# A change to a kernel

A Trainium2 kernel in raw Bass. Each change is traced through the code before it is run; then its result is given, and at the end why.

## The inputs

From the reference program:

~~~python
D_MODEL = 1024
BATCH = 1
SEQ = 128
DEPTH = 1
DEC_BATCH = 1
DEC_SEQ = 1024
PAST_LEN = 256
GRID_W = 64
EPS = 1e-6
HG_HEADS = 4
HG_DK = 128
HG_DV = 128
HG_KW = HG_HEADS * HG_DK
HG_VW = HG_HEADS * HG_DV
HG_CHUNK = 32
LRU_W = D_MODEL // 2
LRU_BLOCKS = 8
LRU_BW = LRU_W // LRU_BLOCKS
CONV_W = 4
LRU_C = 8.0
PK_HEADS = 8
N_KEYS = 128
N_EXPERTS = N_KEYS * N_KEYS
PK_TOPK = 16
PK_DQ = 256
PK_DH = PK_DQ // 2
PK_TOKEN_BLOCK = 128
IN_SIZES = (HG_KW, HG_KW, HG_KW, HG_VW, HG_VW, LRU_W, LRU_W, D_MODEL, D_MODEL)
IN_W = sum(IN_SIZES)
IN_SPLITS = tuple(sum(IN_SIZES[:i + 1]) for i in range(len(IN_SIZES) - 1))
kernel_name = 'hybrid_hgrn2_rglru_peer_diffusion_step'
_drawn_inputs = setup_inputs
def setup_inputs(seed: int = 0) -> dict:
    key = jax.random.key(seed)
    ks = jax.random.split(key, 32)
    D = D_MODEL
    def nrm(k, shape, s):
        return jax.random.normal(k, shape, jnp.float32) * s
    a_c = jax.random.uniform(ks[18], (DEPTH, 2, LRU_W), jnp.float32, 0.9, 0.999)
    sig = a_c ** (1.0 / LRU_C)
    lru_lambda = jnp.log(sig) - jnp.log1p(-sig)
    return {
        'x_prompt': nrm(ks[0], (BATCH, SEQ, D), 1.0),
        'x_sample': nrm(ks[1], (DEC_BATCH, DEC_SEQ, D), 1.0),
        'state_hgrn': nrm(ks[2], (DEC_BATCH, DEPTH, 2, HG_HEADS, HG_DK, HG_DV), 0.5),
        'state_rglru': nrm(ks[3], (DEC_BATCH, DEPTH, 2, LRU_W), 0.5),
        'c': nrm(ks[4], (DEC_BATCH, D), 1.0),
        'c_ctx': nrm(ks[5], (D,), 1.0),
        'w_mod': nrm(ks[6], (DEPTH, D, 6 * D), 0.5 * D ** -0.5),
        'b_mod': nrm(ks[7], (DEPTH, 6 * D), 0.01),
        'norm1': 1.0 + nrm(ks[8], (DEPTH, D), 0.02),
        'w_in': nrm(ks[9], (DEPTH, D, IN_W), D ** -0.5),
        'hg_lb_logits': nrm(ks[10], (2, DEPTH + 1, HG_KW), 0.5),
        'hg_norm': 1.0 + nrm(ks[11], (DEPTH, HG_DV), 0.02),
        'lru_conv_w': nrm(ks[12], (DEPTH, CONV_W, LRU_W), CONV_W ** -0.5),
        'lru_conv_b': nrm(ks[13], (DEPTH, LRU_W), 0.01),
        'lru_w_r': nrm(ks[14], (DEPTH, 2, LRU_BLOCKS, LRU_BW, LRU_BW), LRU_BW ** -0.5),
        'lru_b_r': nrm(ks[15], (DEPTH, 2, LRU_W), 0.01),
        'lru_w_i': nrm(ks[16], (DEPTH, 2, LRU_BLOCKS, LRU_BW, LRU_BW), LRU_BW ** -0.5),
        'lru_b_i': nrm(ks[17], (DEPTH, 2, LRU_W), 0.01),
        'lru_lambda': lru_lambda,
        'w_branch_a': nrm(ks[19], (DEPTH, HG_VW, D), HG_VW ** -0.5),
        'w_branch_b': nrm(ks[20], (DEPTH, LRU_W, D), LRU_W ** -0.5),
        'w_out': nrm(ks[21], (DEPTH, D, D), D ** -0.5),
        'norm2': 1.0 + nrm(ks[22], (DEPTH, D), 0.02),
        'pk_w_q': nrm(ks[23], (DEPTH, D, PK_HEADS * PK_DQ), D ** -0.5),
        'pk_sub_keys': nrm(ks[24], (DEPTH, 2, PK_HEADS, N_KEYS, PK_DH), PK_DH ** -0.5),
        'pk_u': nrm(ks[25], (DEPTH, N_EXPERTS, D), D ** -0.5),
        'pk_v': nrm(ks[26], (DEPTH, N_EXPERTS, D), PK_HEADS ** -0.5),
        'norm_f': 1.0 + nrm(ks[27], (D,), 0.02),
    }
def setup_inputs(seed=0):
    import zlib
    import numpy as np
    out = dict(_drawn_inputs(seed))
    spreads = {}
    factors = {'state_hgrn': 25.897,
     'state_rglru': 3.644,
     'norm1': 3.446,
     'hg_norm': 8.0,
     'lru_b_r': 41.112,
     'lru_b_i': 31.492,
     'norm2': 23.061,
     'norm_f': 9.453,
     'lru_conv_b': 4.316}
    for name, (base, spread) in spreads.items():
        noise = np.random.default_rng([zlib.crc32(name.encode()), seed]).standard_normal(out[name].shape)
        drawn = base * np.exp(spread * noise) if base else spread * noise
        out[name] = __import__('jax').numpy.asarray(drawn.astype(out[name].dtype))
    for name, factor in factors.items():
        out[name] = (out[name] * factor).astype(out[name].dtype)
    return out
~~~

## The kernel

This version passes the check below. Parts that the changes do not touch are left out, as marked.

~~~python
from contextlib import ExitStack
import numpy as np
import concourse.bass as bass
from concourse import mybir
ALU = mybir.AluOpType
ACT = mybir.ActivationFunctionType
F32 = mybir.dt.float32
I32 = mybir.dt.int32
U32 = mybir.dt.uint32
AX_X = mybir.AxisListType.X
P = 128
D = 1024
KD = D // P
N_CTX = 128
N_LAT = 1024
T = N_CTX + N_LAT
TILES = T // P
NCH = 3
CH = T // NCH
# ... lines 20 to 22 left out
HEADS = 4
CHUNK = 32
# ... lines 25 to 29 left out
MOD1 = 2 * D // 512
# ... lines 31 to 41 left out
HALF = P // 2
EARLY = 3
TA = EARLY * P
PIECE = 2 * P
# ... lines 46 to 53 left out
A_HB = A_OA + HEADS * T
A_W = A_HB + HEADS * T
A_BUF = A_W + NB * D
XR_W = T + 8
A_S = A_BUF + 17 * T + XR_W
NS = 12
A_ATT = A_S + NS * P
A_KET = A_ATT + 4 * P
A_SM = A_KET + 4 * P
A_WRI = A_SM + T + CHUNK
# ... lines 64 to 66 left out
A_MG = A_BUF
A_WM = A_W
WM = 24 * P
A_SIG = A_MG + KD * T
A_WO = A_END - KD * D
A_MOD = A_SIG + 4 * CH
A_SMALL = A_MOD + 6 * D
assert A_MOD + KD * 512 + 4 * 512 == A_SMALL and A_SMALL + 512 <= A_WO
assert A_WM + 2 * WM <= A_BUF and TA + 3 * PIECE == T
WM_STRIPS = 8
assert WM == WM_STRIPS * TA
A_KEY = 16 * D
A_XB = KD * D
assert A_XB + 4 * D <= A_KEY and A_KEY + 16 * P <= A_W and 9 * D <= KD * T
# ... lines 81 to 103 left out
def build(nc, xT, x_tok, cT, w_mod, b_mod, n1T, w_in, par, wri, s0, w_mg, w_out, n2, nf, w_q, keys,
          uv, y_out, hg_out, lru_out, mod_d, x1_d):
    ctx = ExitStack()
    sb = lambda name, shape, dt=F32: nc.alloc_sbuf_tensor(name, shape, dt)
    sem = lambda name: nc.alloc_semaphore(name)
    AR = sb("arena", [P, A_END])
    ident = sb("ident", [P, P])
# ... lines 111 to 116 left out
    sh1 = sb("sh1", [P, KD, 2])
    w1 = sb("w1", [P, KD, 2])
    eps = sb("eps", [P, 1])
    pick = sb("pick", [P, 2, 2])
    pr = sb("pr", [P, HEADS, NPAR])
    ps_ = sb("ps_", [P, HEADS, 40])
# ... lines 123 to 125 left out
    PS = nc.alloc_psum_tensor("ps", [P, 8, 512], F32)
    hT = AR[:, A_HT:A_OA].rearrange("p (k t) -> p k t", k=KD)
    oA = AR[:, A_OA:A_HB].rearrange("p (k t) -> p k t", k=HEADS)
    hB = AR[:, A_HB:A_W].rearrange("p (k t) -> p k t", k=HEADS)
    W = AR[:, A_W:A_BUF].rearrange("p (b k c) -> p b k c", b=NB, k=KD)
    buf = lambda n: AR[:, A_BUF + n * T:A_BUF + (n + 1) * T]
    Q, SG, K, CUM = buf(0), [buf(1), buf(2)], [buf(3), buf(4)], buf(5)
    QD, KI, KE = [buf(6), buf(7)], [buf(8), buf(9)], [buf(10), buf(11)]
    V, XC, R, I = buf(12), buf(13), [buf(14), buf(15)], [buf(16), AR[:, A_BUF + 17 * T + 0:A_BUF + 17 * T + 0 + T]]
    XR = AR[:, A_BUF + 17 * T:A_BUF + 17 * T + XR_W]
    S = AR[:, A_S:A_ATT].rearrange("p (n v) -> p n v", n=NS)
    ATT = AR[:, A_ATT:A_KET].rearrange("p (d n t) -> p d n t", d=2, n=2)
    KET = AR[:, A_KET:A_SM].rearrange("p (n k) -> p n k", n=2)
    SM = AR[:, A_SM:A_WRI]
    WRI = AR[:, A_WRI:A_S0].rearrange("p (g c) -> p g c", g=4)
    S0 = AR[:, A_S0:A_SF].rearrange("p (d v) -> p d v", d=2)
    SF = AR[:, A_SF:A_SF + 2 * P].rearrange("p (d v) -> p d v", d=2)
    WMOD = AR[:, A_BUF:A_BUF + MOD1 * 4096].rearrange("p (n k c) -> p n k c", n=MOD1, k=KD)
    a_mrow = A_BUF + MOD1 * 4096
    MROW, BROW = AR[:, a_mrow:a_mrow + 2 * D], AR[0:2, a_mrow + 2 * D:a_mrow + 4 * D]
# ... lines 146 to 156 stand in the diff
    MACC = [[AR[:, A_MOD + 4096 + 4 * 512:A_MOD + 4096 + 5 * 512], WMOD2[u][:, 0]] for u in range(2)]
    BROW2 = [AR[0:2, A_MOD + 4096 + n * 512:A_MOD + 4096 + (n + 1) * 512] for n in range(2, 4)]
    Vt = V.rearrange("p (t v) -> p t v", t=TILES)
    ROOT = [CUM, SG[1]]
    s_c, s_ms = sem("consts_ready"), sem("consts_step")
    l_x, l_c, l_b, s_silu = [sem(f"l_x{n}") for n in range(KD // 2)], sem("l_c"), sem("l_b"), sem("silu_ready")
    l_mw, l_mw2 = [sem(f"l_mw{c}") for c in range(MOD1)], [sem(f"l_mw_late{u}") for u in range(2)]
    m_ready, m_evac, s_dv = sem("mod_ready"), sem("mod_evac"), sem("dve_chain")
    tanh_w = sem("tanh_written")
    t_ready, w1_ready = sem("modT_ready"), sem("w1_ready")
# ... lines 167 to 195 left out
    def z_of(h, b, n):
        return PS[:, (h * ZC + b * NCH + n) % 2, 0:CH]
    def turned(n):
        return PS[:, (3, 6, 7)[n], 0:CH]
    def share(j):
        return PS[:, 3 + j, 0:P]
    OUT = PS[:, 7, 0:P]
# ... lines 203 to 227 left out
    WMG = [AR[:, A_WM + n * WM:A_WM + (n + 1) * WM].rearrange("p (b c) -> p b c", c=P) for n in range(2)]
    SIG = [[AR[:, A_SIG + (2 * n + g) * CH:A_SIG + (2 * n + g + 1) * CH] for g in range(2)] for n in range(2)]
    WOA = AR[:, A_WO:A_WO + KD * D].rearrange("p (k c) -> p k c", k=KD)
    bw = lambda n: AR[:, A_W + n * D:A_W + (n + 1) * D]
    MIXT = [bw(3), bw(3), bw(4)]
    H2A = [bw(6), bw(3), bw(4)]
    bm = lambda n: AR[:, A_MOD + n * D:A_MOD + (n + 1) * D]
    N2A, W2A, SH2A = bm(0), [bm(1), bm(3), bm(3)], [bm(2), bm(4), bm(4)]
    XA, G1A = [bw(0), bm(5), bw(2)], [bw(4), bw(5), bw(5)]
    strips = AR[:, 0:A_W].rearrange("p (s t) -> p s t", s=16)
    WMB_IN = [strips[:, u * WM_STRIPS:(u + 1) * WM_STRIPS, 0:TA] for u in range(2)]
    WMB = lambda u, w: strips[:, u * WM_STRIPS + w // 3, (w % 3) * P:(w % 3 + 1) * P]
# ... lines 240 to 246 left out
    YA, ZA = MG[:, :, 0:P], MG[:, :, P:2 * P]
    WOB = AR[:, 0:KD * D].rearrange("p (k c) -> p k c", k=KD)
    xb = lambda n: AR[:, A_XB + n * D:A_XB + (n + 1) * D]
    XB, MIXB, G1B = [xb(0), xb(1)], xb(2), xb(3)
# ... lines 251 to 265 stand in the diff
    small = [A_SMALL]
    def sm(*shape, dt=F32):
        n = int(np.prod(shape))
        ap = AR[:, small[0]:small[0] + n]
        small[0] += n
        assert small[0] <= A_WO
# ... lines 272 to 276 left out
    st, warm = sm(8), orms[:, 0:1]
# ... lines 278 to 298 left out
    h2_st, l_h2, st_sc, l_sc = sem("h2_stored"), sem("l_h2"), [sem("score_st0"), sem("score_st1")], sem("l_scores")
    l_g2, l_nf = sem("l_g2"), sem("l_nf")
    l_xn, l_xe, l_y = sem("l_xn"), sem("l_xe"), sem("l_sum")
    n_sq, n_sd, h2_r, h2t_r, h2t_e = sem("n_square"), sem("n_sd"), sem("h2_ready"), sem("h2T_ready"), sem("h2T_evac")
# ... lines 303 to 310 left out
    e_sq, e_sd, y_r, y_st = (sem(x) for x in ("end_square", "end_sd", "y_ready", "y_stored"))
    it_r, hv_r = sem("iota_ready"), sem("half_identities_ready")
    PAIR_STEPS, FRONT_STEPS, END_STEPS = 16, 2, 4
    END_ORDER = (2, 1, 3, 0, 4, 5, 6, 7, 8)
# ... lines 315 to 339 left out
    def stage_b_sp(sp, ends_out):
        def mod_weights(j, ks=slice(0, KD)):
            sp.dma_start(WMOD2[j % 2][:, ks], w_mod[j + MOD1][:, ks]).then_inc(l_mw2[j % 2], 16)
        def mod_bias(j):
            u = j % 2
            sp.dma_start(BROW2[u], b_mod[:, (j + MOD1) * 512:(j + MOD1 + 1) * 512]).then_inc(l_mw2[u], 16)
        for ks in (slice(1, KD), slice(0, 1)):
            mod_weights(0, ks)
        ends_out(HEADS - 1)
        mod_bias(0)
        sp.wait_ge(hg_done, HEADS * NCH)
# ... lines 351 to 353 left out
        sp.wait_ge(st_out, 48 * HEADS)
        sp.dma_start(WOA, w_out).then_inc(l_wo, 16)
        for j in range(KD):
            u = j % 2
            if j + 2 < KD:
# ... lines 359 to 362 left out
                sp.wait_ge(m_ready, j + 1 + MOD1)
# ... lines 364 to 366 left out
            sp.wait_ge(m_evac, j + 1 + MOD1)
            sp.dma_start(mod_d[:, (j + MOD1) * 512:(j + MOD1 + 1) * 512], MROW2[u]).then_inc(md_out[u], 16)
# ... lines 369 to 386 left out
        sp.wait_ge(m_evac, MODC)
# ... lines 388 to 396 left out
        for t in range(1, EARLY):
            sp.wait_ge(x1_r, t + 1)
            sp.dma_start(x1_d[t], XA[t]).then_inc(x1_a[t], 16)
        sp.wait_ge(h2_r, EARLY)
        sp.dma_start(h2_d, H2A[2]).then_inc(h2_st, 16)
        staged = [n for n, (i, t) in enumerate(QUERY_ORDER) if t]
        def score_in(t, i):
            u = staged.index(query_number(i, t))
            sp.wait_ge(c_pair, (t * PAIRS + i - 1) * PAIR_STEPS + 2)
            sp.wait_ge(st_sc[u % 2], 16 * (u // 2 + 1))
# ... lines 407 to 428 left out
        sp.dma_start(H2[0], h2_d).then_inc(l_h2, 16)
# ... lines 430 to 445 left out
        for t in range(EARLY, TILES):
# ... lines 447 to 450 left out
            sp.dma_start(x1_d[t], XB[t % 2]).then_inc(x1_a[t % 2], 16)
            if t + 2 < TILES:
                sp.wait_ge(x1_a[t % 2], 16 * ((t - EARLY) // 2 + 2))
                sp.dma_start(XB[t % 2], x_tok[t + 2]).then_inc(l_xa[t % 2], 16)
# ... lines 455 to 483 stand in the diff
                finished(1)
            elif t == EARLY + 1:
# ... lines 486 to 491 stand in the diff
    def stage_b_pool(pool):
        pool.wait_ge(m_ready, MODC)
        nc.gpsimd.iota(iota, pattern=[[1, TOPK]], base=0, channel_multiplier=0,
                       allow_small_or_imprecise_dtypes=True).then_inc(it_r, 1)
        for t in range(TILES):
            for s in range(SLOTS):
# ... lines 498 to 502 left out
                elif n == 5:
                    pool.wait_ge(h2_r, EARLY)
# ... lines 505 to 515 left out
    def stage_b_pe(pe, finish_heads):
        SOURCES = ((hT, 0, KD), (hT, KD, KD), (oA, 2 * KD, HEADS), (hB, 2 * KD + HEADS, HEADS))
        def merge_early(j, sources=range(4)):
# ... lines 519 to 523 left out
            for g in sources:
# ... lines 525 to 527 left out
                if j == 0 and g == 0:
                    pe.wait_ge(s_r, HEADS * NSU)
                    pe.wait_ge(o_a, HEADS * TI)
                if j == 0 and g == 2:
                    pe.wait_ge(hg_done, HEADS * NCH)
                    pe.wait_ge(lru_done, HEADS + 1)
                if j == 1 and g == 0:
                    pe.wait_ge(z_free, HEADS * ZC)
                if g == 3 and j:
                    pe.wait_ge(m_evac, MOD1 + j)
                for k in range(nk):
                    mm = nc.tensor.matmul(PS[:, 4 * (1 - u) + g, 0:TA], WMG[u][:, w0 + k, :], act_in[:, k, 0:TA],
# ... lines 540 to 542 left out
            mm.then_inc(mg_ready, 1)
        def mod_block(j):
# ... lines 545 to 548 left out
            for c in range(2):
                mm = nc.tensor.matmul(PS[0:2, 4 * u + 3, :], pick[:, c, :], MACC[u][c],
                                      start=(c == 0), stop=(c == 1))
            mm.then_inc(m_ready, 1)
        def mix(t, n, ks=range(KD)):
            wo, bank = (WOA, 2 * (t % 2) + n) if t < EARLY else (WOB, 4 + 2 * (1 - t % 2) + n)
            if n == 0 and ks[0] == 0:
                if t == 0:
                    pe.wait_ge(l_wo, 16)
                    pe.wait_ge(mg_free, KD)
                    pe.wait_ge(m_evac, MODC - 1)
# ... lines 560 to 564 left out
            for k in ks:
                mm = nc.tensor.matmul(PS[:, bank, :], MG[:, k, t * P:(t + 1) * P], wo[:, k, n * 512:(n + 1) * 512],
                                      start=(k == 0), stop=(k == KD - 1))
            if n == 1 and ks[-1] == KD - 1:
                mm.then_inc(mix_r, 1)
        def front(t):
            pe.wait_ge(h2_r, t + 1)
            rows, banks = (H2A[t], (6, 7)) if t < EARLY else (H2[t % 2], (4, 7))
            if t == 0:
                pe.wait_ge(m_evac, MODC)
# ... lines 575 to 581 left out
            for k in range(KD):
                mm = nc.tensor.transpose(PS[:, banks[k // 4], (k % 4) * P:(k % 4 + 1) * P],
                                         rows[:, k * P:(k + 1) * P], ident[:])
            mm.then_inc(h2t_r, 1)
        def queries_early(n, half):
# ... lines 587 to 593 left out
            for c in range(2):
                for k in range(KD):
                    mm = nc.tensor.matmul(PS[:, 4, half * PIECE + c * P:half * PIECE + (c + 1) * P],
                                          WQP[buf][:, k, c], H2TA[t][:, k, :],
                                          start=(k == 0), stop=(k == KD - 1))
            if half == 1:
                mm.then_inc(q_r, 1)
        def queries(t, i, c):
# ... lines 602 to 607 left out
            for k in range(KD):
                mm = nc.tensor.matmul(PS[:, 4, c * P:(c + 1) * P], WQ[:, k, (i * 4 + c) * P:(i * 4 + c + 1) * P],
                                      H2T[:, k, :], start=(k == 0), stop=(k == KD - 1))
            if c == 3:
                mm.then_inc(q_r, 1)
        def score(n, i):
# ... lines 614 to 621 left out
            for c in range(4):
                key = KEYA(i * 4 + c) if n < PAIRS * EARLY else KEYS[:, (i * 4 + c) * P:(i * 4 + c + 1) * P]
                mm = nc.tensor.matmul(PS[:, 6, c * P:(c + 1) * P], QTS[:, c * P:(c + 1) * P], key,
                                      start=True, stop=True)
            mm.then_inc(sc_r, 1)
        def merge_late(n):
# ... lines 628 to 632 left out
            for g, (act_in, w0, nk) in enumerate(SOURCES):
# ... lines 634 to 640 left out
                mm = nc.tensor.matmul(PS[:, 4 + g, 0:CH], WMB(j % 2, m), act_in[:, k, sl],
                                      start=(k == 0), stop=(k == nk - 1))
            if m == 2 * KD - 1:
                mm.then_inc(mg_gates, 1)
            elif m == 23:
                mm.then_inc(mg_ready, 1)
        def products(t, g):
# ... lines 648 to 654 left out
            for n in range(2):
                for turned in range(GRP):
                    s = (n0 + turned) % RING
                    for r in range(2):
                        rows = slice(r * HALF, (r + 1) * HALF)
                        c = (r + turned) % 2
                        mm = nc.tensor.matmul(PS[c * HALF:(c + 1) * HALF, 2 * r + n, :], DG[rows, s, :],
                                              RG[s][rows, D + n * 512:D + (n + 1) * 512],
                                              start=(g == 0), stop=(g == GROUPS - 1))
            mm.then_inc(v_used, GRP)
# ... lines 665 to 708 left out
    def stage_b_act(act):
        A = nc.scalar.activation
        for j in range(KD):
            act.wait_ge(mg_ready, j + 1)
            for g in range(2):
                ins = A(SIG[j % 2][g], PS[:, 4 * (1 - j % 2) + g, 0:TA], ACT.Sigmoid)
            ins.then_inc(mg_sig, 1)
        A(warm, eps[:], ACT.Sqrt)
        def row_norm(t):
            if t < EARLY:
                act.wait_ge(x1_r, t + 1)
# ... lines 720 to 726 stand in the diff
        def rows_out(t):
            act.wait_ge(h2t_r, t + 1)
            banks = (6, 7) if t < EARLY else (4, 7)
            to = H2TA[t] if t < EARLY else H2T
            for n in range(2):
                cp = A(to[:, 4 * n:4 * n + 4, :], PS[:, banks[n], :].rearrange("p (k c) -> p k c", c=P), ACT.Copy)
            cp.then_inc(h2t_e, 1)
        def queries_out(n):
# ... lines 735 to 737 left out
            A(QTS, PS[:, 4, :], ACT.Copy).then_inc(q_e, 1)
        staged = [n for n, (i, t) in enumerate(QUERY_ORDER) if t]
        def scores_out(n):
            act.wait_ge(sc_r, n + 1)
            to = SCS
            if n in staged:
                u = staged.index(n)
                to = STG[u % 2]
                if u >= 2:
                    act.wait_ge(st_sc[u % 2], 16 * (u // 2))
# ... lines 748 to 756 left out
            A(to, PS[:, 6, :], ACT.Copy).then_inc(sc_e, 1)
            if n in staged:
                i, t = QUERY_ORDER[n]
                act.wait_ge(sc_e, n + 1)
                act.dma_start(sc_d[t, i], to).then_inc(st_sc[u % 2], 16)
        def gates(t, i):
            act.wait_ge(top_r, t * PAIRS + i + 1)
            A(BEST, BEST, ACT.Exp).then_inc(ge_r, 1)
        def merge_late(c):
# ... lines 766 to 773 stand in the diff
                ins = A(SIG[c % 2][g], PS[:, 4 + g, 0:CH], ACT.Sigmoid)
            ins.then_inc(mg_sig, 1)
        def turned_sums(t):
            act.wait_ge(v_used, (t + 1) * SLOTS)
# ... lines 778 to 781 left out
            else:
                z = in_strips(ZB)
                if t == 2:
                    act.wait_ge(c_rows, 1)
                else:
                    act.wait_ge(y_r, END_ORDER.index(t))
            for r in range(2):
                to, fro = slice(r * HALF, (r + 1) * HALF), slice((1 - r) * HALF, (2 - r) * HALF)
                A(z[to], PS[fro, 2 * r:2 * r + 2, :].rearrange("p b (x c) -> p (b x) c", c=P), ACT.Copy)\
                    .then_inc(acc_free, 1)
        def end(k):
            act.wait_ge(e_sq, k + 1)
            A(st[:, 3:4], st[:, 2:3], ACT.Sqrt, bias=eps[:], scale=1.0 / D).then_inc(e_sd, 1)
        row_norm(0)
        act.dma_start(x1_d[0], XA[0]).then_inc(x1_a[0], 16)
        for r in range(2):
            rows = slice(r * HALF, (r + 1) * HALF)
            A(halves[rows], ident[rows, rows], ACT.Copy).then_inc(hv_r, 1)
# ... lines 800 to 813 left out
        b, after = Between(), Between()
# ... lines 815 to 831 left out
        for k, t in enumerate(END_ORDER[:-1]):
# ... lines 833 to 843 left out
    def stage_b_dve(dve):
        v = nc.vector
        def mod_sums(j, ks=range(KD)):
            u = j % 2
            dve.wait_ge(l_mw2[u], 48 * (j // 2 + 1))
            for k in ks:
                if k:
                    dve.wait_ge(m_sum, j * KD + k)
                elif j:
                    dve.wait_ge(m_ready, MOD1 + j)
                for c in range(2):
# ... lines 855 to 859 left out
                    else:
                        ins = v.scalar_tensor_tensor(out=MACC[u][c], in0=WMOD2[u][:, k], scalar=cs[:, k, c:c + 1],
                                                     in1=MACC[u][c], op0=ALU.mult, op1=ALU.add)
                ins.then_inc(m_sum, 1)
        def merged(n, bank, j, sl, width):
            sig = SIG[n % 2]
            for g in range(2):
                ins = v.tensor_tensor(sig[g][:, 0:width], PS[:, bank + g, 0:width], sig[g][:, 0:width], ALU.mult)
            ins.then_inc(mg_ch, 1)
            dve.wait_ge(mg_ch, n + 1)
            v.tensor_tensor(MG[:, j, sl], sig[0][:, 0:width], sig[1][:, 0:width], ALU.add).then_inc(mg_free, 1)
        dve.wait_ge(hg_done, HEADS * NCH)
        for j in range(KD):
# ... lines 873 to 878 left out
            dve.wait_ge(m_ready, MOD1 + j + 1)
            if j >= 2:
                dve.wait_ge(md_out[u], 16 * (j // 2))
            v.tensor_tensor(MROW2[u], PS[0:2, 4 * u + 3, :], BROW2[u], ALU.add).then_inc(m_evac, 1)
# ... lines 883 to 887 left out
        def x1(t):
# ... lines 889 to 899 left out
            v.tensor_tensor(o, PS[:, bank:bank + 2, :].rearrange("p b c -> p (b c)"), g1, ALU.mult).then_inc(mix_f, 1)
            dve.wait_ge(mix_f, t + 1)
            v.tensor_tensor(x, o, x, ALU.add).then_inc(x1_r, 1)
        def rows_ready(w2, n2_):
            v.scalar_tensor_tensor(out=w2, in0=w2, scalar=1.0, in1=n2_, op0=ALU.add, op1=ALU.mult)
        def front(t):
            ch = Chain(dve, c_front, t * FRONT_STEPS)
            dve.wait_ge(n_sd, t + 1)
# ... lines 908 to 914 stand in the diff
            assert ch.n == FRONT_STEPS
        class Top16:
            lo, hi = slice(0, 8), slice(8, 16)
            def __init__(self, ch, n, vals, idx, src, work):
# ... lines 919 to 939 left out
        class Pair:
# ... lines 941 to 955 left out
            def candidates(self):
# ... lines 957 to 959 left out
                self.ch(v.tensor_tensor(cand, sv[:, :, 0, :].unsqueeze(3).to_broadcast(four),
                                        sv[:, :, 1, :].unsqueeze(2).to_broadcast(four), ALU.add), alone=True)
# ... lines 962 to 980 left out
            def experts(self):
                ch, at = self.ch, self.at
                for z in range(2):
                    ins = v.tensor_reduce(EE[:, z], oh[z], AX_X, ALU.add)
                ch(ins)
                v.scalar_tensor_tensor(out=EIDX[self.tn % 3][:, at], in0=EE[:, 0].rearrange("p a k -> p (a k)"),
                                       scalar=float(NKEYS), in1=EE[:, 1].rearrange("p a k -> p (a k)"),
                                       op0=ALU.mult, op1=ALU.add)
                dve.wait_ge(ge_r, self.m + 1)
                ch(v.tensor_reduce(st[:, 5:7], BEST, AX_X, ALU.add))
                ch(v.reciprocal(st[:, 5:7], st[:, 5:7]))
                v.tensor_tensor(GATE[self.tn % 3][:, at].rearrange("p (a k) -> p a k", a=2), BEST,
                                st[:, 5:7].unsqueeze(2).to_broadcast([P, 2, TOPK]), ALU.mult).then_inc(pair_done, 1)
                dve.wait_ge(pair_done, self.m + 1)
                assert ch.n == PAIR_STEPS, ch.n
# ... lines 996 to 1009 left out
        class End:
            def __init__(self, t):
                self.t, self.k = t, END_ORDER.index(t)
                self.ch = Chain(dve, c_end, self.k * END_STEPS)
                self.y, self.z = (YA, ZA) if t < 2 else (in_strips(Y), in_strips(ZB))
            def read_sums(self):
# ... lines 1016 to 1022 left out
                for r in range(2):
                    rows = slice(r * HALF, (r + 1) * HALF)
                    v.tensor_copy(self.y[rows], PS[rows, 2 * r:2 * r + 2, :].rearrange("p b (x c) -> p (b x) c", c=P))\
                        .then_inc(acc_free, 1)
            def add_sums(self):
                dve.wait_ge(acc_free, 4 * (self.t + 1))
                ins = v.tensor_tensor(self.y, self.y, self.z, ALU.add)
# ... lines 1030 to 1033 left out
            def scale(self):
                g2 = G2B
                if self.t < 2:
                    dve.wait_ge(l_y, 16 if self.t == 1 else 32)
                    self.ch.n += 1
                    v.nop().then_inc(c_end, 1)
                    if self.t == 0:
                        dve.wait_ge(l_g2, 32)
                        g2 = ZB
# ... lines 1043 to 1052 stand in the diff
                self.ch(v.reciprocal(st[:, 7:8], st[:, 3:4]))
                v.scalar_tensor_tensor(out=Y, in0=Y, scalar=st[:, 7:8], in1=NFB, op0=ALU.mult,
                                       op1=ALU.mult).then_inc(y_r, 1)
                assert self.ch.n == END_STEPS, self.ch.n
# ... lines 1057 to 1085 left out
        def late_rows():
            dve.wait_ge(l_rows, 96)
            v.scalar_tensor_tensor(out=W2B, in0=W2B, scalar=1.0, in1=ZB, op0=ALU.add, op1=ALU.mult).then_inc(c_rows, 1)
# ... lines 1089 to 1100 left out
        dve.wait_ge(h2_r, EARLY)
        for n in range(TILES * GROUPS):
            t = n // GROUPS
            h2 = (H2A[0], H2A[1], H2[0])[t] if t < EARLY else H2[t % 2]
            if n == 2 * GROUPS:
                dve.wait_ge(l_h2, 16)
            for s in range(n * GRP, (n + 1) * GRP):
                dve.wait_ge(gathered[s % RING], 16 * (s // RING + 1))
                u = RG[s % RING][:, 0:D]
                ins = v.tensor_tensor_reduce(u, u, h2, 1.0, 0.0, ALU.mult, ALU.add, PRE[:, s % RING:s % RING + 1])
# ... lines 1111 to 1117 left out
            step()
    block = ctx.enter_context(nc.Block())
    @block.sync
    def _(sp):
        sp.dma_start(cs[:], cT).then_inc(l_c, 16)
        sp.dma_start(n1[:], n1T).then_inc(l_c, 16)
        sp.dma_start(pr[:], par.rearrange("h p n -> p h n")).then_inc(l_par, 16)
        for k in range(0, KD, 2):
            sp.dma_start(hT[:, k:k + 2], xT[:, k:k + 2]).then_inc(l_x[k // 2], 16)
        sp.dma_start(BROW, b_mod[:, 0:2 * D]).then_inc(l_b, 16)
        for c in range(MOD1):
            sp.dma_start(WMOD[:, c], w_mod[c]).then_inc(l_mw[c], 16)
        def weights(h, b):
            sp.dma_start(W[:, b], w_in[h, b]).then_inc(l_w[b], 16)
        def gate_weights(h):
            for half in range(2):
                a = half * 64
# ... lines 1135 to 1149 left out
        for h in range(HEADS):
            last = h == HEADS - 1
# ... lines 1152 to 1167 left out
    def _(pool):
        ch = Chain(pool, s_ms)
        ch(nc.gpsimd.memset(ones[:], 1.0))
        ch(nc.gpsimd.affine_select(out=mask_f[:], in_=ones[:], compare_op=ALU.is_ge, fill=0.0, base=0,
                                   pattern=[[1, P]], channel_multiplier=-1))
        ch(nc.gpsimd.affine_select(out=mask_b[:], in_=ones[:], compare_op=ALU.is_ge, fill=0.0, base=0,
                                   pattern=[[-1, P]], channel_multiplier=1))
        ch(nc.gpsimd.affine_select(out=ident[:], in_=mask_f[:], compare_op=ALU.is_ge, fill=0.0, base=0,
                                   pattern=[[-1, P]], channel_multiplier=1))
        for m in (mask_f, mask_b):
            v = m[:].rearrange("p (c t) -> p c t", c=CPT)
            ch(nc.gpsimd.affine_select(out=v, in_=v, compare_op=ALU.is_ge, fill=0.0, base=0,
                                       pattern=[[-CHUNK, CPT], [0, CHUNK]], channel_multiplier=1))
            ch(nc.gpsimd.affine_select(out=v, in_=v, compare_op=ALU.is_ge, fill=0.0, base=CHUNK - 1,
                                       pattern=[[CHUNK, CPT], [0, CHUNK]], channel_multiplier=-1))
# ... lines 1183 to 1187 left out
        ch(nc.gpsimd.memset(AR[:, A_ATT:A_SM], 0.0))
        ch(nc.gpsimd.memset(AR[:, A_SM:A_WRI], 1.0))
        ch(nc.gpsimd.memset(SM.rearrange("p (n c) -> p n c", c=CHUNK)[:, :, 0:1], 0.0))
        nc.gpsimd.memset(AR[:, A_WRI:A_S0], 0.0).then_inc(s_c, 1)
        stage_b_pool(pool)
# ... lines 1193 to 1202 stand in the diff
            for k in range(KD):
                g = k % CPT
# ... lines 1205 to 1218 stand in the diff
                pe.wait_ge(on_r, h * NCH + n + 1)
                for u in range(CH // P):
                    t = n * (CH // P) + u
                    mm = nc.tensor.transpose(turned(n)[:, u * P:(u + 1) * P], K[0][:, t * P:(t + 1) * P], ident[:])
                mm.then_inc(nt_r, 1)
        for h in range(HEADS):
# ... lines 1225 to 1229 left out
            def project(b, n, ks=range(KD)):
# ... lines 1231 to 1235 left out
                if b == B_V:
                    for u in range(CH // P):
                        t = n * (CH // P) + u
                        for k in ks:
                            mm = nc.tensor.matmul(z[:, u * P:(u + 1) * P], hT[:, k, t * P:(t + 1) * P],
                                                  w[:, k, :], start=(k == 0), stop=(k == KD - 1))
                else:
                    for k in ks:
                        if h == 0 and b == B_FF:
                            pe.wait_ge(h_ready, n * KD + k + 1)
                        mm = nc.tensor.matmul(z, w[:, k, :], hT[:, k, n * CH:(n + 1) * CH],
                                              start=(k == 0), stop=(k == KD - 1))
                if ks[-1] == KD - 1:
                    mm.then_inc(z_ready, 1)
# ... lines 1250 to 1254 left out
            def lru_gates(it):
# ... lines 1256 to 1258 left out
                for swap in range(2):
                    g, n = divmod(2 * it + swap, NCH)
                    z = z_bank(B_GATES + g, n)
                    for a in range(2):
                        rows, to = half_of(a), half_of(a ^ swap)
                        mm = nc.tensor.matmul(z[to], WRI[rows, g, rows], XC[rows, n * CH:(n + 1) * CH],
                                              start=True, stop=True)
                    mm.then_inc(z_ready, 1)
# ... lines 1267 to 1272 left out
            def scores(it):
# ... lines 1274 to 1279 left out
                nc.tensor.transpose(PS[:, 2, 0:P], KE[d][:, sl], ident[:])
                nc.tensor.matmul(PS[:, 2, P:2 * P], KI[d][:, sl], QD[d][:, sl],
                                 start=True, stop=True).then_inc(ket_r, 1)
            def shares(it):
# ... lines 1284 to 1286 left out
                for j in range(CPT):
                    rows = slice(j * CHUNK, (j + 1) * CHUNK)
                    mm = nc.tensor.matmul(share(j), KET[rows, it % 2, 0:P], Vt[rows, tile_of(it), :],
                                          start=True, stop=True)
                mm.then_inc(ds_r, 1)
            def outputs(it):
# ... lines 1293 to 1297 left out
                for jj in range(CPT):
                    j = jj if d == 0 else CPT - 1 - jj
                    st, cnt = reads[it, jj]
                    if cnt is not None:
                        pe.wait_ge(s_r, h * NSU + cnt)
                    c = slice(tt * P + j * CHUNK, tt * P + (j + 1) * CHUNK)
                    mm = nc.tensor.matmul(OUT[j * CHUNK:(j + 1) * CHUNK], QD[d][:, c], st,
                                          start=False, stop=True)
                mm.then_inc(o_r, 1)
# ... lines 1307 to 1319 left out
        stage_b_pe(pe, lambda: turn_head(HEADS - 1))
    @block.scalar
    def _(act):
# ... lines 1323 to 1339 left out
        for n in range(NCH):
            act.wait_ge(ssq_r, n + 1)
            A(RS[:, n * CH:(n + 1) * CH], PS[:, 3 + n, 0:CH], ACT.Sqrt, bias=eps[:], scale=1.0 / D).then_inc(sd_r, 1)
        for c in range(MOD1):
            act.wait_ge(m_ready, c + 1)
            A(MROW[:, c * 512:(c + 1) * 512], PS[:, MOD_BANK[c], :], ACT.Copy).then_inc(m_evac, 1)
        act.wait_ge(h_ready, KD)
        act.wait_ge(s_c, 2)
        for h in range(HEADS):
# ... lines 1349 to 1383 left out
            def ket_out(it):
# ... lines 1385 to 1388 left out
                A(KET[:, it % 2, :], PS[:, 2, 0:2 * P], ACT.Copy).then_inc(ket_e, 1)
# ... lines 1390 to 1441 left out
    def _(dve):
        v = nc.vector
        ch = Chain(dve, s_dv)
# ... lines 1445 to 1448 left out
        v.tensor_tensor(ps_[:, :, 4:8].rearrange("p h (d l) -> p h d l", d=2), lg,
                        ps_[:, :, 0:2].unsqueeze(3).to_broadcast([P, HEADS, 2, 2]), ALU.subtract)
# ... lines 1451 to 1455 left out
        v.tensor_scalar(ps_[:, :, 18:20], ps_[:, :, 16:18], 1.0, None, ALU.add).then_inc(pa[2], 1)
        ch(v.tensor_tensor(ps_[:, :, 2:4], ex[:, :, :, 0], ex[:, :, :, 1], ALU.add))
        ch(v.reciprocal(ps_[:, :, 2:4], ps_[:, :, 2:4]))
        ch(v.tensor_tensor(ps_[:, :, 24:26], ex[:, :, :, 0], ps_[:, :, 2:4], ALU.mult))
        v.tensor_scalar(ps_[:, :, 26:28], ps_[:, :, 24:26], -1.0, 1.0, ALU.mult, ALU.add)
        ch(v.tensor_scalar(ps_[:, :, 22:24], ps_[:, :, 18:20], -1.0, None, ALU.add))
        ch(v.tensor_scalar(ps_[:, :, 28:30], ps_[:, :, 22:24], 0.0, None, ALU.is_equal))
        ch(v.tensor_tensor(ps_[:, :, 22:24], ps_[:, :, 22:24], ps_[:, :, 28:30], ALU.add))
        ch(v.reciprocal(ps_[:, :, 22:24], ps_[:, :, 22:24]))
        dve.wait_ge(pa[3], 1)
        ch(v.tensor_tensor(ps_[:, :, 20:22], ps_[:, :, 20:22], ps_[:, :, 28:30], ALU.add))
        ch(v.tensor_tensor(ps_[:, :, 20:22], ps_[:, :, 20:22], ps_[:, :, 22:24], ALU.mult))
        ch(v.tensor_tensor(ps_[:, :, 20:22], ps_[:, :, 20:22], ps_[:, :, 16:18], ALU.mult))
        ch(v.tensor_scalar(ps_[:, :, 30:32], lam, -1.0, 0.0, ALU.mult, ALU.max))
        ch(v.tensor_tensor(ps_[:, :, 20:22], ps_[:, :, 20:22], ps_[:, :, 30:32], ALU.add))
        v.tensor_scalar(ps_[:, :, 34:36], ps_[:, :, 20:22], LRU_C / 2, None, ALU.mult)
        v.tensor_scalar(ps_[:, :, 36:38], ps_[:, :, 20:22], -LRU_C, None, ALU.mult).then_inc(pa[4], 1)
        dve.wait_ge(s_c, 1)
        v.tensor_reduce(GSUM, ident[:].rearrange("p (g c) -> p c g", c=CHUNK)[:, 0:2, :], AX_X, ALU.add)
        for k in range(KD):
            dve.wait_ge(sq_r, k + 1)
            if k == 0:
                ins = v.tensor_copy(SS, SQ[0])
            else:
                dve.wait_ge(sq_a, k)
                ins = v.tensor_tensor(SS, SS, SQ[k % 2], ALU.add)
            ins.then_inc(sq_a, 1)
# ... lines 1483 to 1489 left out
            ch(ins)
        def modulated(n):
            for k in range(KD):
                for s, sl in ((0, slice(0, N_CTX)), (1, slice(N_CTX, CH))) if n == 0 else ((1, third(n)),):
# ... lines 1494 to 1508 stand in the diff
        normed(2)
        modulated(2)
        dve.wait_ge(s_c, 2)
        v.memset(ef[:], 0.0).then_inc(lru_done, 1)
        for h in range(HEADS):
            def forget(d):
                dve.wait_ge(z_free, h * ZC + NCH * ((B_FF, B_FB)[d] + 1))
                ch(v.tensor_scalar(SG[d], SG[d], ps_[:, h, 26 + d:27 + d], ps_[:, h, 24 + d:25 + d],
                                   ALU.mult, ALU.add))
                v.tensor_scalar(K[d], SG[d], -1.0, 1.0, ALU.mult, ALU.add).then_inc(f_r[d], 1)
            def sums(d):
# ... lines 1520 to 1522 left out
                if d == 0:
                    ins = v.tensor_tensor_scan(CUM, SM[:, 0:T], SG[0], 0.0, ALU.mult, ALU.add)
                else:
                    ins = v.tensor_tensor_scan(CUM[:, ::-1], SM[:, 1:T + 1][:, ::-1], SG[1][:, ::-1], 0.0,
                                               ALU.mult, ALU.add)
                ins.then_inc(cum_r[d], 1)
                dve.wait_ge(cum_r[d], h + 1)
                cv = CUM.rearrange("p (c t) -> p c t", t=CHUNK)
                e = CHUNK - 1 if d == 0 else 0
                v.tensor_tensor(KE[d].rearrange("p (c t) -> p c t", t=CHUNK),
                                cv[:, :, e:e + 1].to_broadcast([P, NCK, CHUNK]), cv,
# ... lines 1534 to 1551 left out
            for j in range(4):
                for a, o, n in ((0, 0, N_CTX), (N_CTX + 3, N_CTX, N_LAT)):
                    xs, xo = XR[:, a + j:a + j + n], XC[:, o:o + n]
                    cw = pr[:, h, P_CW + j:P_CW + j + 1]
                    if j == 0:
                        ins = v.tensor_scalar(xo, xs, cw, pr[:, h, P_CB:P_CB + 1], ALU.mult, ALU.add)
                    else:
                        ins = v.scalar_tensor_tensor(out=xo, in0=xs, scalar=cw, in1=xo, op0=ALU.mult,
                                                     op1=ALU.add)
# ... lines 1561 to 1565 left out
            def lru(it):
# ... lines 1567 to 1569 left out
                if part == 0:
                    dve.wait_ge(t2_r[d], h + 1)
                    v.tensor_tensor(I[d], I[d], XC, ALU.mult)
                    ch(v.scalar_tensor_tensor(out=ROOT[d], in0=R[d], scalar=1.0, in1=ROOT[d], op0=ALU.add,
# ... lines 1574 to 1576 left out
                else:
                    for a, n, first in ((0, N_CTX, 0.0), (N_CTX, N_LAT, pr[:, h, P_H0 + d:P_H0 + d + 1])):
# ... lines 1579 to 1581 left out
                        ins = v.tensor_tensor_scan(views[0], views[1], views[0], first, ALU.mult, ALU.add)
                    ch(ins)
            O = K[0]
            def out_of(it):
# ... lines 1586 to 1590 left out
                else:
                    v.tensor_tensor(o, OUT, o, ALU.add).then_inc(o_a, 1)
# ... lines 1593 to 1595 left out
            for it in range(TI):
# ... lines 1597 to 1603 left out
                for jj in range(CPT):
# ... lines 1605 to 1607 left out
                    st, cnt = reads[it, jj]
# ... lines 1609 to 1612 left out
                    ins = v.scalar_tensor_tensor(out=to, in0=st, scalar=dec[:, d, c:c + 1],
                                                 in1=share(j), op0=ALU.mult, op1=ALU.add)
# ... lines 1615 to 1693 left out
~~~

## The check

Each version is built for the chip and then run in the instruction-level simulator with its race detector on. The run must end, and the outputs must be finite and agree with the reference within bounds. A version can fail by a data race, a semaphore race, a deadlock, NaN or inf, wrong values, a read of memory that it has not written, or a refusal by the build. The simulator fills memory that was never written with NaN and refuses most reads of bytes that still belong to an earlier tile.

## Change 1, to the kernel above

~~~diff
--- before.py
+++ after.py
@@ -146,11 +146,12 @@
     a_cs = a_mrow + 4 * D
     CSP = AR[:, a_cs:a_cs + KD * CHUNK].rearrange("p (k c) -> p k c", c=CHUNK)
     GSUM = AR[:, a_cs + KD * CHUNK:a_cs + KD * CHUNK + 2]
+    BT = AR[:, a_cs + KD * CHUNK + 2:a_cs + KD * CHUNK + 2 + 4 * KD].rearrange("p (s k c) -> p s k c", s=2, c=2)
     a_sq = A_OA
     SQ = [AR[:, a_sq + n * T:a_sq + (n + 1) * T] for n in range(2)]
     RS, SS = (AR[:, a_sq + n * T:a_sq + (n + 1) * T] for n in (2, 3))
     MOD_BANK = (0, 1, 6, 7)
-    assert a_cs + KD * CHUNK + 2 <= A_ATT and 4 <= HEADS
+    assert a_cs + KD * CHUNK + 2 + 4 * KD <= A_ATT and 4 <= HEADS
     MG = AR[:, A_MG:A_SIG].rearrange("p (k t) -> p k t", k=KD)
     WMOD2 = [AR[:, A_MOD:A_MOD + 4096].rearrange("p (k c) -> p k c", k=KD), MG[:, :, TA:TA + 512]]
     MROW2 = [AR[0:2, A_MOD + 4096 + n * 512:A_MOD + 4096 + (n + 1) * 512] for n in range(2)]
@@ -251,15 +252,17 @@
     WQ = AR[:, 0:A_KEY].rearrange("p (k c) -> p k c", k=KD)
     KEYS = AR[:, A_KEY:A_KEY + 16 * P]
     st2 = lambda n: AR[:, A_MG + n * D:A_MG + (n + 1) * D]
-    XN, XE, H2T_, W2B, SH2B, G2B, NFB, Y, ZB = [st2(n) for n in range(9)]
+    X_A, X_B, H2T_, W2B, SH2B, G2B, NFB, Y, ZB = [st2(n) for n in range(9)]
+    XR3 = [X_A, X_B, AR[:, A_SIG:A_SIG + D]]
+    x_home = lambda t: XR3[t % EARLY] if t >= EARLY or t == 0 else XR3[2]
     H2T = H2T_.rearrange("p (k t) -> p k t", k=KD)
     H2 = [bw(6), bw(3)]
     RG = [AR[:, A_WO + n * 2 * D:A_WO + (n + 1) * 2 * D] for n in range(4)]
     RG += [AR[:, A_MOD + n * 2 * D:A_MOD + (n + 1) * 2 * D] for n in range(3)] + [AR[:, A_W + 4 * D:A_W + 6 * D]]
     SC_, CD_ = bw(0), bw(1)
     DG = bw(2)[:, 0:RING * HALF].rearrange("p (s c) -> p s c", s=RING)
-    QTS = AR[:, A_SIG + 512:A_SIG + 1024]
-    STG = [bw(2)[:, 512:1024], AR[:, A_SIG + 1024:A_SIG + 1536]]
+    QTS = AR[:, A_SIG + 1024:A_SIG + 1536]
+    STG = [bw(2)[:, 512:1024], AR[:, A_SIG + 512:A_SIG + 1024]]
     SCS, SCW = SC_[:, 0:512], SC_[:, 512:1024]
     CAND, CANDW = CD_[:, 0:512], CD_[:, 512:1024]
     OH = [CD_[:, 0:512], CD_[:, 512:1024]]
@@ -455,29 +458,30 @@
         for u in range(2):
             sp.wait_ge(x1_a[u], 16 * ((TILES - EARLY) // 2 + 1))
         sp.wait_ge(sum_st, 32)
-        sp.dma_start(XN, x1_d[EARLY]).then_inc(l_xn, 16)
+        sp.dma_start(x_home(EARLY), x1_d[EARLY]).then_inc(l_xn, 16)
         sp.dma_start(W2B, row(mod_d[1, 4 * D:5 * D])).then_inc(l_rows, 16)
         sp.dma_start(ZB, row(n2)).then_inc(l_rows, 16)
         sp.dma_start(SH2B, row(mod_d[1, 3 * D:4 * D])).then_inc(l_rows, 16)
         for n in range(4):
             sp.dma_start(WQ[:, 2 * n:2 * n + 2, :], w_q[:, 2 * n:2 * n + 2, :]).then_inc(l_wq, 16)
-        sp.dma_start(XE, x1_d[END_ORDER[0]]).then_inc(l_xe, 16)
+        sp.dma_start(x_home(END_ORDER[0]), x1_d[END_ORDER[0]]).then_inc(l_xe, 16)
         sp.dma_start(G2B, row(mod_d[1, 5 * D:6 * D])).then_inc(l_g2, 16)
         sp.dma_start(NFB, row(nf)).then_inc(l_nf, 16)
         sp.wait_ge(h2_r, EARLY + 1)
-        sp.dma_start(XN, x1_d[EARLY + 1]).then_inc(l_xn, 16)
+        sp.dma_start(x_home(EARLY + 1), x1_d[EARLY + 1]).then_inc(l_xn, 16)
         def finished(k):
             sp.wait_ge(y_r, k + 1)
             sp.dma_start(y_out[END_ORDER[k]], Y).then_inc(y_st, 16)
-            if k + 1 < TILES:
-                sp.dma_start(XE, x1_d[END_ORDER[k + 1]]).then_inc(l_xe, 16)
+            if k + 1 < TILES and END_ORDER[k + 1] < EARLY:
+                early = END_ORDER[k + 1]
+                sp.dma_start(x_home(early), x1_d[early]).then_inc(l_xe, 16)
+        def residual_in(t):
+            sp.wait_ge(h2_r, t)
+            sp.dma_start(x_home(t), x1_d[t]).then_inc(l_xn, 16)
         def sum_in(k):
             sp.wait_ge(y_st, 16 * k)
             sp.dma_start(Y, sum_d[END_ORDER[k]]).then_inc(l_y, 16)
         for t in range(EARLY, TILES):
-            if t + 2 < TILES:
-                sp.wait_ge(h2_r, t + 2)
-                sp.dma_start(XN, x1_d[t + 2]).then_inc(l_xn, 16)
             finished(END_ORDER.index(t - 1))
             if t == EARLY:
                 sum_in(1)
@@ -486,6 +490,8 @@
                 sp.dma_start(ZB, row(mod_d[0, 5 * D:6 * D])).then_inc(l_g2, 16)
                 sum_in(3)
                 finished(3)
+            if t + 2 < TILES:
+                residual_in(t + 2)
         finished(TILES - 1)
         sp.wait_ge(y_st, 16 * TILES)
         sp.wait_ge(st_out, 48 * HEADS)
@@ -720,7 +726,7 @@
                 x, junk = XA[t], H2A[t]
             else:
                 act.wait_ge(l_xn, 16 * (t - EARLY + 1))
-                x, junk = XN, H2T_
+                x, junk = x_home(t), H2T_
             A(junk, x, ACT.Square, accum_out=st[:, 0:1]).then_inc(n_sq, 1)
             act.wait_ge(n_sq, t + 1)
             A(st[:, 1:2], st[:, 0:1], ACT.Sqrt, bias=eps[:], scale=1.0 / D).then_inc(n_sd, 1)
@@ -766,8 +772,7 @@
             act.wait_ge(mg_gates, c + 1)
             if c < 2:
                 act.wait_ge(sc_r, len(QUERY_ORDER))
-                if c:
-                    act.wait_ge(st_sc[1], 16 * 4)
+                act.wait_ge(st_sc[1], 16 * 4)
             else:
                 act.wait_ge(mg_free, KD + c - 1)
             for g in range(2):
@@ -908,7 +913,7 @@
             if t < EARLY:
                 x, w2, sh2, h2 = XA[t], W2A[t], SH2A[t], H2A[t]
             else:
-                x, w2, sh2, h2 = XN, W2B, SH2B, H2[t % 2]
+                x, w2, sh2, h2 = x_home(t), W2B, SH2B, H2[t % 2]
             ch(v.reciprocal(st[:, 4:5], st[:, 1:2]))
             ch(v.scalar_tensor_tensor(out=h2, in0=x, scalar=st[:, 4:5], in1=w2, op0=ALU.mult, op1=ALU.mult))
             v.tensor_tensor(h2, h2, sh2, ALU.add).then_inc(h2_r, 1)
@@ -1043,10 +1048,11 @@
                 dve.wait_ge(l_g2, 16)
                 self.ch(v.tensor_tensor(Y, Y, g2, ALU.mult))
             def residual(self):
-                dve.wait_ge(l_xe, 16 * (self.k + 1))
-                self.ch(v.tensor_tensor(Y, Y, XE, ALU.add))
+                if self.t < EARLY:
+                    dve.wait_ge(l_xe, 16 * (EARLY - self.t))
+                self.ch(v.tensor_tensor(Y, Y, x_home(self.t), ALU.add))
             def square(self):
-                v.tensor_tensor_reduce(XE, Y, Y, 1.0, 0.0, ALU.mult, ALU.add, st[:, 2:3]).then_inc(e_sq, 1)
+                v.tensor_tensor_reduce(x_home(self.t), Y, Y, 1.0, 0.0, ALU.mult, ALU.add, st[:, 2:3]).then_inc(e_sq, 1)
             def norm(self):
                 dve.wait_ge(e_sd, self.k + 1)
                 dve.wait_ge(l_nf, 16)
@@ -1193,10 +1199,20 @@
     @block.tensor
     def _(pe):
         pe.wait_ge(s_c, 1)
+        pe.wait_ge(l_b, 16)
+        for n in range(2 * KD):
+            mm = nc.tensor.transpose(PS[:, 2, 2 * n:2 * n + 2], BROW[:, n * P:(n + 1) * P], ident[0:2, 0:2])
+        mm.then_inc(t_ready, 1)
         pe.wait_ge(sq_a, KD)
         for n in range(NCH):
             nc.tensor.matmul(PS[:, 3 + n, 0:CH], ones[:], SS[:, n * CH:(n + 1) * CH],
                              start=True, stop=True).then_inc(ssq_r, 1)
+        def turn_rows(c):
+            pe.wait_ge(m_evac, c + 1)
+            for n in range(4 * c, 4 * c + 4):
+                mm = nc.tensor.matmul(PS[:, 2, 64 + 2 * n:66 + 2 * n], MROW[:, n * P:(n + 1) * P], GSUM,
+                                      start=True, stop=True)
+            return mm
         pe.wait_ge(s_silu, 1)
         for c in range(MOD1):
             pe.wait_ge(l_mw[c], 16)
@@ -1205,14 +1221,9 @@
                 mm = nc.tensor.matmul(PS[g * CHUNK:(g + 1) * CHUNK, MOD_BANK[c], :], CSP[:, k, :], WMOD[:, c, k, :],
                                       start=(k < CPT), stop=(k >= KD - CPT))
             mm.then_inc(m_ready, 1)
-        pe.wait_ge(l_b, 16)
-        for n in range(2 * KD):
-            if n % 4 == 0:
-                pe.wait_ge(m_evac, n // 4 + 1)
-            nc.tensor.matmul(PS[:, 2, 2 * n:2 * n + 2], BROW[:, n * P:(n + 1) * P], ident[0:2, 0:2],
-                             start=True, stop=False)
-            mm = nc.tensor.matmul(PS[:, 2, 2 * n:2 * n + 2], MROW[:, n * P:(n + 1) * P], GSUM,
-                                  start=False, stop=True)
+            if c:
+                turn_rows(c - 1)
+        mm = turn_rows(MOD1 - 1)
         mm.then_inc(t_ready, 1)
         def turn_head(h):
             for n in range(NCH):
@@ -1494,15 +1505,17 @@
                     ins = v.tensor_scalar(hT[:, k, sl], hT[:, k, sl], w1[:, k, s:s + 1], sh1[:, k, s:s + 1],
                                           ALU.mult, ALU.add)
                 ins.then_inc(h_ready, 1)
+        dve.wait_ge(t_ready, 1)
+        ch(v.tensor_copy(BT, PS[:, 2, 0:4 * KD].rearrange("p (s k c) -> p s k c", s=2, c=2)))
         roots(0)
         normed(0)
         roots(1)
         normed(1)
         roots(2)
-        dve.wait_ge(t_ready, 1)
-        mt = PS[:, 2, 0:4 * KD].rearrange("p (s k c) -> p s k c", s=2, c=2)
-        v.tensor_copy(sh1[:], mt[:, 0])
-        ch(v.tensor_scalar(w1[:], mt[:, 1], 1.0, None, ALU.add))
+        dve.wait_ge(t_ready, 2)
+        mt = PS[:, 2, 64:64 + 4 * KD].rearrange("p (s k c) -> p s k c", s=2, c=2)
+        v.tensor_tensor(sh1[:], mt[:, 0], BT[:, 0], ALU.add)
+        ch(v.scalar_tensor_tensor(out=w1[:], in0=mt[:, 1], scalar=1.0, in1=BT[:, 1], op0=ALU.add, op1=ALU.add))
         ch(v.tensor_tensor(w1[:], w1[:], n1[:].unsqueeze(2).to_broadcast([P, KD, 2]), ALU.mult))
         modulated(0)
         modulated(1)
~~~

### Trace

1. The hunks in order.
- 146: new `BT`, 32 fp32 columns after `GSUM`; the assert grows by 32.
- 251: `XN`, `XE` become `X_A`, `X_B`; a third home `XR3[2]` at `A_SIG:A_SIG+1024`; `x_home(t)`; `QTS` and `STG[1]` swap places.
- 455, 486: SP loads go to `x_home`; `l_xe` loads only for early tiles; `residual_in(t+2)` moves to the end of the trip.
- 720, 908, 1043: ACT `row_norm`, DVE `front` and `End` use `x_home`; the `l_xe` wait becomes `16*(EARLY-t)`.
- 766: `st_sc[1]` is waited on for c=0 too.
- 1193, 1205: PE transposes `BROW` into bank 2 columns 0:32; `turn_rows` writes bank 2 columns 64:96 inside the `c` loop; `t_ready` gets two increments.
- 1494: DVE copies bank 2 columns 0:32 into `BT`, later adds it to columns 64:96.

2. Bank 2, PE side. The 16 transposes write `PS[:, 2, 2n:2n+2]`, columns 0 to 31, on 128 partitions, and the last one raises `t_ready` to 1. MOD1 = 2048/512 = 4. Trip c=0 writes bank 0 only. Trip c=1 writes bank 1, then `turn_rows(0)` writes columns 64 to 71 of bank 2. Trips c=2 and c=3 add columns 72 to 87, and `turn_rows(3)` adds 88 to 95 and raises `t_ready` to 2. The operands are legal: `BROW` slice [2,128], `ident[0:2, 0:2]`, fp32 output [128,2] in PSUM. Each `turn_rows` matmul is `start=True, stop=True` on its own columns. By the Trainium skill, PSUM — Partial Sum Buffer, a first matmul clears bits and not data, so columns 0:32 keep their values.

3. Bank 2, DVE side. `dve.wait_ge(t_ready, 1)` precedes `tensor_copy(BT, PS[:, 2, 0:32])`, so the read follows the transposes. Question: is this read ordered against the `turn_rows(0)` write into the same bank? The same page states that a PE write and a DVE read in one bank and quadrant collide even at disjoint columns. Both accesses span all four quadrants, so an order is required.

4. The waits PE passes between the transposes and `turn_rows(0)`:
- `sq_a >= KD`: DVE raises it in the `for k in range(KD)` loop at line 1474, which stands before the new copy on DVE.
- `s_silu`, `l_mw[c]`: the silu result and the DMAs. `s_silu` is named for an early step, and its increment is not printed.
- `m_evac >= 1`: ACT's copy of bank 0, after `m_ready >= 1`. Before it, ACT runs the three Sqrt activations behind `ssq_r`, which PE raises.

So `turn_rows(0)` depends on PE, ACT and DVE work up to the eighth `sq_a`. The copy signals only through `ch(...)`, that is `s_dv`, and no printed PE or ACT line waits on `s_dv`. ACT lines 1323 to 1339 are left out, but they come before the Sqrt that DVE's `roots` need, and the diff does not touch them. The printed ACT lines 1340 to 1345 wait on no DVE semaphore. No chain runs from the copy to `turn_rows(0)`, and the reverse order exists only through `t_ready >= 2`, which DVE waits on after the copy. The read of bank 2 columns 0:32 and the writes to columns 64:96 are therefore unordered.

5. Can they overlap in time? The copy is free to issue right after the last `sq_a` add. `turn_rows(0)` needs three `ssq` matmuls, two blocks of mod matmuls and an ACT copy. The copy will usually finish first, but this is timing and no semaphore enforces it. The pair stays a PSUM bank conflict with nothing ordering it, present on the first microseconds of every run.

6. The rest of the preamble. ACT's copy c reads `MOD_BANK[c]` in (0,1,6,7) while PE writes another bank, and `turn_rows(c)` reads `MROW` after `m_evac >= c+1`. PE raises `m_ready` c+1 before it waits on `m_evac` c, so no cycle forms. `t_ready` is raised twice by PE, and matmuls complete in order, so values 1 and 2 are unambiguous. The sums are `mt[:,0]+BT[:,0]` and `(mt[:,1]+1)+BT[:,1]`, the same quantities as before, each with one PSUM input. `BT` is written by the copy, and the chain wait protects its later read.

7. Homes by number. `x_home`: 0→X_A, 1→XR3[2], 2→XR3[2], 3→X_A, 4→X_B, 5→XR3[2], 6→X_A, 7→X_B, 8→XR3[2]. `END_ORDER` is (2,1,3,0,4,5,6,7,8). SP first loads tile 3 into X_A, tile 2 into XR3[2], tile 4 into X_B.
- Trip t=3: `finished(0)` waits `y_r >= 1` and loads tile 1 into XR3[2]. The printed `finished(1)` waits `y_r >= 2`, so End(1) is done; then `residual_in(5)` loads XR3[2].
- Trip t=4: `finished(2)` waits `y_r >= 3` (End(3) done with X_A) and loads tile 0 into X_A. `finished(3)` waits `y_r >= 4`; then tile 6 enters X_A.
- Trip t=5: `finished(4)` (End(4)), then tile 7 into X_B.
- Trip t=6: `finished(5)` (End(5)), then tile 8 into XR3[2].

Every reuse follows the `y_r` of the previous holder, which DVE raises after `e_sd`, itself after `square`.

8. Semaphore counts. `l_xe` is raised for tiles 2, 1, 0, and the waits are 16, 32, 48 for t = 2, 1, 0. Each load is issued after the previous tile's End, so only one is in flight. `l_xn`: tile t loads after `h2_r >= t`, which follows the ACT wait on tile t−1's load; the waits 16·(t−2) match. Late tiles need no wait in `residual`, since `front(t)` on DVE followed `n_sd`.

9. Deadlock? The load of tile 5 now waits for End(2) and End(1), and the load of tile 6 for End(3) and End(0). If DVE placed `front(5)` before End(1), the queues would lock. The DVE and ACT schedules (lines 815 to 843, 1057 to 1100) are left out, so this is not decided.

10. The SIG region. CH = 384, so `SIG[0]` covers 0:768 and `SIG[1]` covers 768:1536. `STG[1]` at 512:1024 now overlaps both, and the `st_sc[1]` wait at c=0 covers that. `QTS` at 1024:1536 lies in `SIG[1]` behind `sc_r`. XR3[2] at 0:1024 is loaded after the `x1_a` waits for tiles 3 to 8, which follow the late merges through `mix` and `x1_r`. Late `queries_out` uses `QTS`, outside XR3[2]. No overlap is left open on the printed lines.

11. Weighing. The earliest fault is the unordered pair in bank 2: the DVE copy into `BT` against the matmuls of `turn_rows(0)`, structural on every schedule. The possible deadlock in step 9 comes much later and rests on unprinted lines. If the detector tracks only overlapping bytes or actual overlap in time, the version could pass, since the values are right. The forecast is a data race reported as a PSUM bank conflict on bank 2.

Verdict before the run: it fails with a data race (chance of passing: 36 in 100).

### Result

The version failed with a data race.

~~~text
PsumBankConflict: PSUM bank conflict (core 0): PE WRITE(ps) and the earlier DVE READ(ps) both use PSUM bank 2, partitions 0-31, and nothing orders them: the earlier instruction is DVE instruction #30 and engine PE is only synchronized with DVE instructions through #29.
Prior Instruction I-19113 : DVE TensorCopy wait:S[modT_ready]>=1 out=[dt.float32@arena_set+46338:[[51624, 128], [1, 32]]] in=[dt.float32@ps_set+1024:[[4096, 128], [1, 32]]]  update:S[dve_chain]++1
Current Instruction I-6242 :  PE Matmult wait:S[mod_evac]>=1 out=[dt.float32@ps_set+1088:[[4096, 128], [1, 2]]] in=[dt.float32@arena_set+46336:[[51624, 128], [1, 2]], dt.float32@arena_set+41984:[[51624, 128], [1, 128]]] start_tensor_calc=True stop_tensor_calc=True tile_size=(128, 128) tile_position=(0, 0) 
~~~

## Trying a fix

Steps 3 and 4 found it. DVE instruction #30 is the `BT` copy from bank 2, columns 0:32 (offset 1024); the PE write at 1088 is column 64, `turn_rows(0)`. Its `mod_evac` wait carries PE's knowledge of DVE only through #29. PE must wait for the copy; relaying it through `t_ready` costs no semaphore and leaves both engines' order alone.

~~~diff
--- before.py
+++ after.py
@@ -1209,4 +1209,5 @@
                              start=True, stop=True).then_inc(ssq_r, 1)
         def turn_rows(c):
+            pe.wait_ge(t_ready, 2)
             pe.wait_ge(m_evac, c + 1)
             for n in range(4 * c, 4 * c + 4):
@@ -1507,5 +1508,5 @@
                 ins.then_inc(h_ready, 1)
         dve.wait_ge(t_ready, 1)
-        ch(v.tensor_copy(BT, PS[:, 2, 0:4 * KD].rearrange("p (s k c) -> p s k c", s=2, c=2)))
+        v.tensor_copy(BT, PS[:, 2, 0:4 * KD].rearrange("p (s k c) -> p s k c", s=2, c=2)).then_inc(t_ready, 1)
         roots(0)
         normed(0)
@@ -1513,5 +1514,5 @@
         normed(1)
         roots(2)
-        dve.wait_ge(t_ready, 2)
+        dve.wait_ge(t_ready, 3)
         mt = PS[:, 2, 64:64 + 4 * KD].rearrange("p (s k c) -> p s k c", s=2, c=2)
         v.tensor_tensor(sh1[:], mt[:, 0], BT[:, 0], ALU.add)
~~~

The three increments form one chain: transposes, copy, last row turn. PE writes bank 2 only at count 2, and DVE adds `BT` only at count 3, which includes the copy's own increment. No cycle forms, since the copy needs only the transposes and work ahead of it on DVE. What remains is the change's later part: the residual homes of step 9 and `BT` reaching into `S`, both tied to left-out lines. Passing is likely. Chance of passing: 77 in 100.

The patched version passed the check.

The run confirms that the relay through `t_ready` orders the `BT` copy before `turn_rows`, and that the later loads end in the simulator; the patched version was not run on a chip. It cures the fault and gives up only the unordered overlap of the two accesses. One sentence of the try is too wide: PE's transposes write bank 2 before count 1, and it is the row turns that wait for count 2. The `mod_evac` wait is on ACT's copy of bank 0; PE's printed link to DVE is the earlier `pe.wait_ge(sq_a, KD)`.

## Why change 1 failed

The deciding rule is in the Trainium skill, PSUM — Partial Sum Buffer: the guard goes by bank and quadrant, not by address. Before the change one `t_ready`, raised behind the last matmul into those columns, kept DVE's reads for `sh1` and `w1` after every PE write that the preamble makes there. On a chip an overlap would raise `PSUM_COLLISION` and could corrupt `BT`; whether the two overlap in time is not run.

The trace in hindsight. Steps 3 and 4 decided it and hold on the deciding point. Step 1 puts all of columns 64:96 inside the `c` loop, but `turn_rows(MOD1 - 1)` writes columns 88:96 after it. Step 4's line number is off: the `sq_a` loop opens at line 1475, and line 1474 is the `GSUM` reduction. Step 4 rested partly on left-out ACT lines and on a guess about `s_silu`; the message bears its conclusion out. Step 11's doubt is settled: for these two engines' accesses in PSUM the detector goes by bank and partitions, not by bytes. Step 9's deadlock, resting on unprinted schedules, is absent in the patched version, which keeps those loads and ran to the end in the simulator.

To carry over. When a change puts accesses of two engines in one PSUM bank and quadrant, find the chain of waits that holds the later access until the earlier one has finished; reads and writes count alike, and disjoint columns give no protection.
